# A change to a kernel

A Trainium2 kernel in raw Bass. Each change is traced through the code before it is run; then its result is given, and at the end why.

## The inputs

From the reference program:

~~~python
D_MODEL = 1024
BATCH = 1
SEQ = 1024
DEPTH = 2
N_MIXERS = 3
POOL_WINDOWS = (2, 4, 8, 16)
POOL_GROUPS = len(POOL_WINDOWS)
POOL_GROUP_DIM = D_MODEL // POOL_GROUPS
SGU_CHUNK = 128
SGU_WIDTH = D_MODEL
SGU_HEAD_DIM = 128
SGU_HEADS = SGU_WIDTH // SGU_HEAD_DIM
MLA_HEADS = 16
MLA_Q_LORA = 256
MLA_KV_LORA = 128
MLA_NOPE = 128
MLA_ROPE = 64
MLA_V = 128
ROPE_THETA = 10000.0
Q_BLOCK = 128
D_FF = 4 * D_MODEL
RMS_EPS = 1e-6
LN_EPS = 1e-5
MAX_POS_OFFSET = 4096
N_POOL_LAYERS = len(range(0, DEPTH, N_MIXERS))
N_SGU_LAYERS = len(range(1, DEPTH, N_MIXERS))
N_MLA_LAYERS = len(range(2, DEPTH, N_MIXERS))
DEPTH_2 = 1
GRID_W = 64
HEAD_DIM = 64
D_MIX = D_MODEL
A_HEADS = 8
A_KV_HEADS = 2
B_HEADS = 8
A_WIDTH = A_HEADS * HEAD_DIM
A_KV_WIDTH = A_KV_HEADS * HEAD_DIM
B_WIDTH = B_HEADS * HEAD_DIM
SPLITS = (A_WIDTH, A_KV_WIDTH, A_KV_WIDTH, A_WIDTH, B_WIDTH, B_WIDTH, B_WIDTH, B_WIDTH)
D_IN = sum(SPLITS)
AXIS_DIM = HEAD_DIM // 2
ROPE_PAIRS = AXIS_DIM // 2
def setup_inputs(seed=0):
    out = dict(first_inputs(seed))
    for name, value in second_inputs(seed + 1).items():
        if name != "x":
            out[name + "_2"] = value
    return out
def setup_inputs(seed=0):
    import zlib
    import numpy as np
    out = dict(_drawn_inputs(seed))
    spreads = {}
    factors = {'sgu_ln_g': 4.222,
     'sgu_ln_b': 8.0,
     'sgu_b_s': 2.808,
     'norm_gain_2': 8.0,
     'q_norm_a_2': 8.0,
     'k_norm_a_2': 8.0,
     'na_rpb_2': 35.89,
     'final_norm_gain_2': 7.776}
    for name, (base, spread) in spreads.items():
        noise = np.random.default_rng([zlib.crc32(name.encode()), seed]).standard_normal(out[name].shape)
        drawn = base * np.exp(spread * noise) if base else spread * noise
        out[name] = __import__('jax').numpy.asarray(drawn.astype(out[name].dtype))
    for name, factor in factors.items():
        out[name] = (out[name] * factor).astype(out[name].dtype)
    return out
~~~

## The kernel

This version passes the check below. Parts that the changes do not touch are left out, as marked.

~~~python
import concourse.bass as bass
import numpy as np
from concourse import mybir
F32 = mybir.dt.float32
F32R = mybir.dt.float32r
ALU = mybir.AluOpType
ACT = mybir.ActivationFunctionType
AX_X = mybir.AxisListType.X
P = 128
S = 1024
D = 1024
KT = D // P
NH = 2
H = S // NH
F = 4 * D
UC = 256
UNIT = KT * UC
CHUNKS = F // UC
FT = UC // P
MODS = 6 * KT
STAGES = 4
A_BANKS, D_BANKS = 2, 4
WINDOWS = (2, 4, 8, 16)
HD = 64
QT = S // P
GRID = 64
# ... lines 27 to 62 left out
    def add(self, **more):
        for name, k in more.items():
            self.n[name] += k
# ... lines 66 to 85 left out
def reach(eng, sem, count):
    if not isinstance(count, int) or count > 0:
        eng.wait_ge(sem, count)
def build(nc, x_in, cols_in, const_in, ada_w, pool_w, sgu_in, sgu_ws, sgu_bs, sgu_out, w1, w2,
          rope_in, mask_in, w_in2, rpb, w_out2, out):
    top = [(nc.sbuf_base + 31) // 32 * 32]
    def sb(name, shape, dt=F32, at=None):
        size = 4 * int(np.prod(shape[1:]))
        where = top[0] if at is None else at
        if at is None:
            top[0] += (size + 31) // 32 * 32
        assert where + size <= nc.sbuf_usable_end, name
        return nc.alloc_sbuf_tensor_at(name, shape, dt, offset=where)
    cols = sb("cols", [P, NCOLS])
    const = sb("const", [P, NCONST])
    ones = sb("ones", [P, P])
    epsc = sb("epsc", [P, 3])
    root = sb("root", [P, 1])
    c_act = sb("c_act", [P, KT])
    mod = sb("mod", [P, 2, MODS])
    gain = sb("gain", [P, 5, KT])
    pg = sb("pg", [P, KT])
    std = sb("std", [P, 4])
    std1 = sb("std1", [P, NH, 4])
# ... lines 110 to 113 left out
    X = sb("X", [P, KT, S])
    h_at = top[0]
    Hhi = sb("Hhi", [P, KT, S], F32R)
    Hlo = sb("Hlo", [P, KT, S], F32R)
    m_at = top[0]
    Mhi = sb("Mhi", [P, 2, FT, S], F32R)
    Mlo = sb("Mlo", [P, 2, FT, S], F32R)
    Whi = sb("Whi", [P, 2, UNIT], F32R)
    Wlo = sb("Wlo", [P, 2, UNIT], F32R)
    stage = sb("stage", [P, STAGES, UNIT])
    t_at = top[0]
# ... lines 125 to 129 left out
    acc_at = top[0] = t_at + 16 * S
    acc = sb("acc", [P, D])
    SUM2 = sb("SUM2", [P, H], at=m_at)
    Vhi = sb("Vhi", [P, 2, KT, P], F32R, at=t_at)
    Vlo = sb("Vlo", [P, 2, KT, P], F32R, at=t_at + 4 * 2 * S)
    ws = sb("ws", [P, KT, P], at=acc_at)
    bs = sb("bs", [P, KT, P])
    WShi = sb("WShi", [P, 2, P], F32R)
    WSlo = sb("WSlo", [P, 2, P], F32R)
    V = sb("V", [P, KT, D], at=m_at)
    bstat = sb("bstat", [P, KT, 2, 6], at=t_at)
# ... lines 141 to 159 stand in the diff
    QX = nc.dram_tensor("q_heads", (2, 16, HD, S), F32).ap()
    KX = nc.dram_tensor("k_heads", (2, 12, HD, S), F32).ap()
    VX = nc.dram_tensor("v_heads", (12, S, 2, HD), F32).ap()
    NF, NI = 14 * GRID, 9 * GRID
    BX = nc.dram_tensor("position_bias", (8, P, NF + NI), F32).ap()
    OH = sb("OH", [P, SLOTS, H], F32R, at=m_at)
    OL = sb("OL", [P, SLOTS, H], F32R, at=m_at + 4 * SLOTS * H)
    TA3 = sb("TA3", [P, 3, H], at=x_at + 20 * S)
    rope = sb("rope", [P, 2, S], at=acc_at)
# ... lines 169 to 183 left out
    PE_ = sb("probs", [P, 2, S], at=t_at)
# ... lines 185 to 193 left out
    PS_ALL = nc.alloc_psum_tensor("banks", [P, 8, H], F32)
    A, Dn, B6, B7 = PS_ALL[:, 0:2, :], PS_ALL[:, 2:6, :], PS_ALL[:, 6, :], PS_ALL[:, 7, :]
    SB_, TP, OB = PS_ALL[:, 0:4, :], PS_ALL[:, 4:6, :], PS_ALL[:, 6:8, :]
    def col(name):
        a, b = COLS[name]
        return cols[:, a:b]
    def con(name):
        a, b = CONST[name]
        return const[:, a:b]
    def half(hf):
        return slice(hf * H, (hf + 1) * H)
    def stats(hf):
        return (B6, A[:, 1, :])[hf]
    def pair_of(hf, v):
        return stats(hf)[:, 0:8].rearrange("p (t v) -> p v t", v=2)[:, v, :]
# ... lines 209 to 212 left out
    def adds(order, i):
        return sum(1 <= tile(order, n)[1] < KT - 1 for n in range(i + 1))
    def complete(order, hf):
# ... lines 216 to 225 stand in the diff
    cols_loaded, const_loaded = sem("cols_loaded"), sem("const_loaded")
    x_loaded = [sem(f"x_loaded{k}") for k in range(KT)]
    stage_in = [sem(f"stage_filled{i}") for i in range(STAGES)]
    unit_done = sem("unit_done")
    w_hi = sem("weight_hi")
    a_ready, a_free = sem("a_ready"), sem("a_free")
    d_ready, d_free = sem("d_ready"), sem("d_free")
    tb_ready = sem("tb_ready")
    ta_ready = sem("ta_ready")
    hi_done, lo_done = sem("hi_done"), sem("lo_done")
    sq_done, sum_done, stat_done = sem("square_done"), sem("sum_done"), sem("stat_done")
    g_sq_ready = sem("g_sq_ready")
    std_ready, both_ready, std1_ready = sem("std_ready"), sem("both_ready"), sem("std1_ready")
    x_rescaled = sem("x_rescaled")
    r1_own, r1_ready = sem("r1_own"), sem("r1_ready")
# ... lines 241 to 250 stand in the diff
    ws_loaded, ws_masked, bs_ready = sem("ws_loaded"), sem("ws_masked"), sem("bs_ready")
    x_stored, x_back, x_back_first = sem("x_stored"), sem("x_back"), sem("x_back_first")
    bs_own, row_sum = sem("bs_own"), sem("row_sum")
# ... lines 254 to 272 left out
    po_ready, out_done = sem("pooled_ready"), sem("out_done")
    def src_in(w, c):
        return w.rearrange("(k p) n -> p k n", p=P)[:, :, bass.ds(c * UC, UC)]
    def src_w2(l, c):
        return w2[l].rearrange("(q p) n -> p q n", p=P)[:, bass.ds(c * FT, FT), :]
    def src_ada(l, cc, q):
        return ada_w[l].rearrange("(k p) n -> p k n", p=P)[:, 2 * q:2 * q + 2, bass.ds(cc * D, D)]
# ... lines 280 to 297 left out
    def walk(eng, parts):
        do = {**dict.fromkeys(STEPS, nothing), **parts}
        T = Tally()
        def ada(l, cc, q):
            do["ada"](T, l, cc, q)
            T.add(u=1, ada=1)
        def mods(l, cc):
            do["mods"](T, l, cc)
            T.add(mod=1)
        def split(src, kind=None):
# ... lines 308 to 332 left out
        def count_norm(dual=False):
            T.add(q=2 * KT, s=0 if dual else 12, st=2 * KT if dual else 4, n=2)
        do["start"](T)
# ... lines 336 to 342 stand in the diff
                step("up", nxt, A4, par, first)
            def down(par, nxt, ahead=4):
                step("down", nxt, D16, mod[:, l, 5 * KT:6 * KT], par, ahead)
            def passes(first, count, with_ada):
                def body(i):
                    for half_pass in range(2):
                        c = 2 * (i + first) + half_pass
                        if with_ada:
                            ada(1, i, 2 * half_pass)
# ... lines 352 to 377 left out
        T.add(sp=1)
# ... lines 379 to 396 left out
        T.add(h=2 * KT)
# ... lines 398 to 405 left out
        T.add(sp=1)
        norm(4)
        ahead = [src_in(w_in2, c) for c in range(1, 13)] + [src_in(w_out2, c) for c in range(4)] + [LOADED] * 2
        for T.lead in range(2):
            do["ahead"](T, ahead[T.lead])
        T.lead = 2
# ... lines 412 to 416 left out
        T.add(c=-1)
        do["v_a"](T)
        T.add(a=2)
        do["vals"](T, 0, P, P)
        stores("vals", 0, P, P)
        T.add(c=1, d=8, o=8, ol=8)
# ... lines 423 to 443 left out
        T.add(h=2 * KT)
# ... lines 445 to 448 left out
        T.add(x=2 * KT)
# ... lines 450 to 452 left out
    def load_head(eng, T, kind, i, e, what, ahead=0):
# ... lines 454 to 470 left out
        if what == "q":
            src = QX[:, bass.ds(head, 1), :, :].rearrange("s h p n -> s (h p) n")
        else:
            src = KX["kh kl".split().index(what), bass.ds(kv, 1), :, :].broadcast_to([2, HD, S])
        for s in range(2):
            eng.dma_start(buffer[s * HD:(s + 1) * HD, e, :].bitcast(F32), src[s]).then_inc(qk_loaded[e], 16)
# ... lines 477 to 479 left out
    with block:
        @block.sync
        def _(sync):
            def load(T, src):
                if src is LOADED:
                    return
                s = (T.n["u"] + T.lead) % STAGES
                reach(sync, unit_done, T("u", 1 - STAGES + T.lead))
                sync.dma_start(stage[:, s, :].rearrange("p (a n) -> p a n", a=src.shape[1]),
                               src).then_inc(stage_in[s], 16)
            def start(T):
                sync.dma_start(cols[:], cols_in).then_inc(cols_loaded, 16)
            def opening(T):
                for k in range(KT):
# ... lines 494 to 506 stand in the diff
            def spill(T):
                if T("sp") == 1:
                    sync.wait_ge(x_back_first, 16 * FT)
                    sync.wait_ge(x_back, 16 * (KT - FT))
                for k in range(KT):
                    sync.wait_ge(d_free, T("d", KT + k + 1 - 16))
                    sync.dma_start(x_saved[k * P:(k + 1) * P, :], X[:, k, :]).then_inc(x_stored, 16)
            def spatial(T):
                sync.wait_ge(unit_done, T("u"))
                sync.wait_ge(mod_done, T("mod"))
# ... lines 517 to 519 left out
            def resplit(T):
                sync.wait_ge(x_stored, 16 * KT * T("sp"))
                for k in range(KT):
                    sync.wait_ge(lo_done, T("h", KT + k + 1))
                    sync.dma_start(X[:, k, :], x_saved[k * P:(k + 1) * P, :]).then_inc(x_back_first if k < FT else x_back, 16)
            def store(T, i, n_dma, lo, pairs):
# ... lines 526 to 528 left out
                for dst, src in pairs:
                    sync.dma_start(dst, src).then_inc(slot_stored[(T.n["o"] + i) % SLOTS], 16)
# ... lines 531 to 583 left out
            def position_bias(h):
                for par in range(2):
                    for row, n, at in ((1 - par, 14, 0), (3 - par, 9, NF)):
                        src = bass.AP(rpb.tensor, (h * 15 + row) * 127 + 63, [[127, n], [-1, GRID], [1, GRID]])
# ... lines 588 to 597 left out
            def finish(T):
                sync.wait_ge(d_free, T("d"))
                for hf in range(NH):
                    for k in range(KT):
                        reach(sync, x_scaled, T("x", KT * hf + k + 1 - 16))
                        sync.dma_start(out[k * P:(k + 1) * P, half(hf)], X[:, k, half(hf)]).then_inc(out_done, 16)
                sync.wait_ge(out_done, 16 * KT * NH)
# ... lines 605 to 609 left out
        def _(pool):
            def start(T):
                nc.gpsimd.memset(ones[:], 1.0).then_inc(set_ready, 1)
                nc.gpsimd.memset(epsc[:, 0:1], EPS).then_inc(set_ready, 1)
                nc.gpsimd.memset(epsc[:, 1:2], LN_EPS).then_inc(set_ready, 1)
                nc.gpsimd.memset(epsc[:, 2:3], EPS * EPS).then_inc(set_ready, 1)
                nc.gpsimd.memset(PH[:, :, 0:PAD], 0.0).then_inc(set_ready, 1)
                nc.gpsimd.memset(PS[:, :, 0:PAD], 0.0).then_inc(set_ready, 1)
                pool.wait_ge(set_ready, 6)
# ... lines 619 to 622 left out
            def add_squares(T, order, i):
# ... lines 624 to 627 left out
                pool.wait_ge(sq_done, T("q", i + 1))
# ... lines 629 to 635 left out
            def constant_term():
                pool.wait_ge(const_loaded, 16)
                pool.wait_ge(own_window, 4)
                nc.gpsimd.tensor_tensor(window[:], window[:], con("invc")[:, 15:64:16], ALU.mult).then_inc(own_window, 1)
                pool.wait_ge(own_window, 5)
                nc.gpsimd.tensor_tensor(window[:], window[:], ones[:, 0:4], ALU.subtract).then_inc(own_window, 1)
                pool.wait_ge(own_window, 6)
                pool.wait_ge(mod_done, 1)
                nc.gpsimd.tensor_tensor(shift[:].rearrange("p (g d) -> p g d", d=2),
# ... lines 645 to 693 stand in the diff
            def down(T, gate, par, ahead, then=None):
                if then not in (None, 4):
                    for i in range(2 * KT):
# ... lines 697 to 700 left out
            def heads(T, what, j, nf):
                if T.n["r"] == 0:
                    pool.wait_ge(lo_done, T("h"))
# ... lines 704 to 711 left out
            def spatial(T):
                pool.wait_ge(ws_loaded, 32)
                for h in range(KT):
                    nc.gpsimd.tensor_tensor(ws[:, h, :], ws[:, h, :], con("tri"), ALU.mult).then_inc(ws_masked, 1)
            def scale(T, u, kind):
                pool.wait_ge(rd_done, T("v", u + 1))
                pool.sem_inc(sums_seen, 1)
                row = PE_[:, u % 2, 0:width(kind, u)]
# ... lines 720 to 778 left out
        def _(act):
            def start(T):
                act.wait_ge(cols_loaded, 16)
                nc.scalar.activation(c_act[:], col("c"), ACT.Silu).then_inc(c_ready, 1)
            def split(T, src):
# ... lines 784 to 787 left out
                nc.scalar.activation(Whi[:, T.n["w"] % 2, :], stage[:, s, :], ACT.Copy).then_inc(w_hi, 1)
            def square(T, order, i, dual=False, flip=0):
# ... lines 790 to 801 left out
                nc.scalar.activation(SQ[:, i % 2, :], X[:, k ^ flip, half(hf)], ACT.Square).then_inc(sq_done, 1)
            def deviation(T, order, hf, dual=False):
                act.wait_ge(set_ready, 6)
                act.wait_ge(stat_done, T("st", complete(order, hf) if dual else 2 * hf + 2))
                reach(act, rstd_own, T("n", hf))
                if dual:
                    nc.scalar.activation(std1[:, hf, :], pair_of(hf, 0), ACT.Sqrt, scale=1.0 / D,
                                         bias=epsc[:, 0:1]).then_inc(std1_ready, 1)
                    act.wait_ge(both_ready, hf + 1)
                source = both[:] if dual else stats(hf)[:, 0:4]
                nc.scalar.activation(std[:], source, ACT.Sqrt, scale=1.0 / D,
                                     bias=epsc[:, 2:3] if dual else epsc[:, 0:1]).then_inc(std_ready, 1)
            def norm_hi(T, which, n):
                hf, k = n // KT, n % KT
                shift = 0.0 if which == 4 else mod[:, which // 2, (which % 2) * 3 * KT + k:(which % 2) * 3 * KT + k + 1]
                act.wait_ge(tb_ready, T("b", n + 1))
                nc.scalar.activation(Hhi[:, k, half(hf)], NB[:, n % 4, :], ACT.Identity, bias=shift).then_inc(hi_done, 1)
            def completed(T, order, i, at, then):
                act.wait_ge(d_free, at)
                square(T, order, i, then == 4, 6 if then == 1 else 0)
                if order == "down":
                    if i == 10:
                        deviation(T, order, 0, then == 4)
# ... lines 825 to 843 stand in the diff
                act.wait_ge(row_ready, cc + 1)
                act.wait_ge(unit_done, 4 * cc + 4)
                for h in range(2):
                    nc.scalar.activation((rows[0:1, cc, half(h)] if cc < 2 else row2[0:1, 0, half(h)]),
                                         row_bank(cc, h), ACT.Copy).then_inc(row_copied, 1)
# ... lines 849 to 877 stand in the diff
                for i in range(4 * j, 4 * j + 4):
                    completed(T, "project", i, i + 1, 1)
            def norm(T, which, order):
# ... lines 881 to 891 left out
            def project(T, j, gate, first, then=None):
                if j == 0 and then is not None:
                    act.wait_ge(set_ready, 6)
# ... lines 895 to 898 left out
            def up(T, par, first):
                for hf in range(NH):
                    for f in range(FT):
                        i = hf * FT + f
                        act.wait_ge(a_ready, T("a", i + 1))
                        if first and i == 0:
                            act.wait_ge(lo_done, T("h"))
                        reach(act, ta_ready, T("t", i - 1))
                        nc.scalar.activation(TB[:, i % 2, :], A[:, i % 2, :], ACT.Relu).then_inc(a_free, 1)
                        act.wait_ge(a_free, T("a", i + 1))
                        act.wait_ge(lo_done, T("h", i - 1))
                        nc.scalar.activation(TA[:, i % 2, :], TB[:, i % 2, :], ACT.Square).then_inc(ta_ready, 1)
                        act.wait_ge(ta_ready, T("t", i + 1))
                        nc.scalar.activation(Mhi[:, par, f, half(hf)], TA[:, i % 2, :], ACT.Copy).then_inc(hi_done, 1)
            def values(T, j):
                for i in range(KT):
                    act.wait_ge(a_ready, T("a", i + 1))
                    nc.scalar.activation(V[:, i, j * UC:(j + 1) * UC], A[:, i % 2, 0:UC], ACT.Gelu).then_inc(a_free, 1)
# ... lines 917 to 978 left out
            def plain(T, what, head):
                for i in range(4):
                    slot = slot_for(T, i)
                    act.wait_ge(d_ready, T("d", i + 1))
                    nc.scalar.activation(OH[:, slot, :], Dn[:, i, :], ACT.Copy,
                                         scale=HD ** -0.5 if what == "q" else 1.0).then_inc(out_hi, 1)
# ... lines 985 to 1007 left out
            def probs_hi(T, u, kind):
                for g, first, m in banks(width(kind, u)):
# ... lines 1010 to 1012 left out
                    nc.scalar.activation(probs_t(PTh, u, kind, first, m), TP[:, g, 0:m * P]
                                         .rearrange("p (k q) -> p k q", q=P), ACT.Copy).then_inc(th_done, 1)
            def lower_half(T, g):
                act.wait_ge(o_ready, T("vg", g + 1))
                reach(act, os_done, T("vg", g - 1))
                nc.scalar.activation(OT[0:HD, g % 2, :], OB[HD:P, g % 2, :], ACT.Copy).then_inc(ot_done, 1)
# ... lines 1019 to 1039 left out
        def _(dve):
# ... lines 1041 to 1043 left out
                instruction.then_inc(dve_own, 1)
                dve.wait_ge(dve_own, own[0])
            def start(T):
                dve.wait_ge(c_ready, 1)
# ... lines 1048 to 1054 stand in the diff
                if q == 0:
                    nc.vector.tensor_scalar(out=acc[:], in0=stage[:, s, 0:D], scalar1=c_act[:, 0:1], scalar2=None,
                                            op0=ALU.mult).then_inc(ada_half, 1)
                else:
                    nc.vector.scalar_tensor_tensor(out=acc[:], in0=stage[:, s, 0:D], scalar=c_act[:, 2 * q:2 * q + 1],
                                                   in1=acc[:], op0=ALU.mult, op1=ALU.add).then_inc(ada_half, 1)
                dve.wait_ge(ada_half, T("ada", 1))
                nc.vector.scalar_tensor_tensor(out=acc[:], in0=stage[:, s, D:2 * D],
                                               scalar=c_act[:, 2 * q + 1:2 * q + 2], in1=acc[:], op0=ALU.mult,
                                               op1=ALU.add).then_inc(unit_done, 1)
# ... lines 1065 to 1071 stand in the diff
                if first == 0:
                    dve.wait_ge(w_hi, T("w", 1 + w - T.n["w"]))
                at = slice(first * UNIT // 2, after * UNIT // 2)
                ins = nc.vector.tensor_tensor(Wlo[:, w % 2, at], stage[:, u % STAGES, at],
                                              Whi[:, w % 2, at].bitcast(F32), ALU.subtract)
                if after == 2:
                    ins.then_inc(unit_done, 1)
            def make_gain(T, which):
                if which == 4:
# ... lines 1081 to 1084 left out
                    nc.vector.tensor_tensor(gain[:, 4, :], col("final_g"), col("gain2"), ALU.mult).then_inc(gain_ready, 1)
                    return
                l, sc = which // 2, (which % 2) * 3 * KT + KT
                dve.wait_ge(mod_done, T("mod"))
# ... lines 1089 to 1091 left out
            def invert(T, hf, dual=False):
# ... lines 1093 to 1102 left out
                dve.wait_ge(std_ready, T("n", hf + 1))
                reach(dve, rstd_ready, T("n", hf))
                nc.vector.reciprocal(rstd[:], std[:]).then_inc(rstd_own, 1)
            def opening(T):
# ... lines 1107 to 1122 stand in the diff
                dve.wait_ge(set_ready, 6)
                dve.wait_ge(tb_ready, 2 * n + 2)
                for j in range(group + 1):
                    chained(nc.vector.tensor_tensor(PS[:, j % 2, PAD:], last[:, PAD:],
                                                    last[:, PAD - reach_back:PAD + S - reach_back], ALU.add))
                    last, reach_back = PS[:, j % 2, :], 2 * reach_back
                chained(nc.vector.scalar_tensor_tensor(out=PO[:, k, :], in0=last[:, PAD:],
                                                       scalar=1.0 / WINDOWS[group], in1=PH[:, n % 2, PAD:],
                                                       op0=ALU.mult, op1=ALU.subtract))
                chained(nc.vector.tensor_tensor(PF[:], last[:, PAD:PAD + 16],
                                                con("invc")[:, group * 16:(group + 1) * 16], ALU.mult))
                nc.vector.tensor_tensor(PO[:, k, 0:16], PF[:], PH[:, n % 2, PAD:PAD + 16],
                                        ALU.subtract).then_inc(po_ready, 1)
            def first_mods(count, *columns):
# ... lines 1137 to 1168 stand in the diff
                    dve.wait_ge(d_ready, i + 1)
                    nc.vector.scalar_tensor_tensor(out=X[:, k, half(hf)], in0=Dn[:, i % D_BANKS, :],
                                                   scalar=pg[:, k:k + 1], in1=X[:, k, half(hf)],
                                                   op0=ALU.mult, op1=ALU.add).then_inc(d_free, 1)
            def split_lo(T, i, out_lo, out_hi):
                dve.wait_ge(hi_done, T("h", i + 1))
                nc.vector.tensor_tensor(out_lo, TA[:, i % 2, :], out_hi.bitcast(F32),
                                        ALU.subtract).then_inc(lo_done, 1)
            def norm_scaled(T, which, n):
# ... lines 1178 to 1182 left out
                nc.vector.scalar_tensor_tensor(out=NB[:, n % 4, :], in0=X[:, k, half(hf)],
                                               scalar=gain[:, which, k:k + 1], in1=(B7, Dn[:, 0, :])[hf],
                                               op0=ALU.mult, op1=ALU.mult).then_inc(tb_ready, 1)
            def norm_lo(T, which, n):
                hf, k = n // KT, n % KT
                shift = 0.0 if which == 4 else mod[:, which // 2, (which % 2) * 3 * KT + k:(which % 2) * 3 * KT + k + 1]
                dve.wait_ge(hi_done, T("h", n + 1))
                nc.vector.scalar_tensor_tensor(out=Hlo[:, k, half(hf)], in0=NB[:, n % 4, :], scalar=shift,
                                               in1=Hhi[:, k, half(hf)].bitcast(F32), op0=ALU.add,
                                               op1=ALU.subtract).then_inc(lo_done, 1)
# ... lines 1193 to 1233 left out
            def spatial(T):
                dve.wait_ge(ws_loaded, 32)
                dve.wait_ge(row_sum, 1)
                for h in range(KT):
                    bank = (B6, B7)[h // 4]
# ... lines 1239 to 1264 left out
            def mix(T, j):
                for h in range(2):
                    head = 2 * j + h
                    for hf in range(NH):
# ... lines 1269 to 1272 left out
                        bank = Dn[:, i % D_BANKS, :]
# ... lines 1274 to 1374 left out
            def row_maxima(T, u, kind, n):
# ... lines 1376 to 1379 left out
                else:
# ... lines 1381 to 1387 left out
                    bank = SB_[:, 2 * (u % 2):2 * (u % 2) + 2, :].rearrange("p b n -> p (b n)")[:, 0:n]
# ... lines 1389 to 1451 left out
        def _(pe):
            def product(out_bank, hi_lo_w, hi_lo_x, start, stop):
                (whi, wlo), (xhi, xlo) = hi_lo_w, hi_lo_x
                nc.tensor.matmul(out_bank, whi, xhi, start=start, stop=False)
                nc.tensor.matmul(out_bank, whi, xlo, start=False, stop=False)
                return nc.tensor.matmul(out_bank, wlo, xhi, start=False, stop=stop)
            def weights(T, at):
                c = T.n["c"] % 2
                return Whi[:, c, at:at + P], Wlo[:, c, at:at + P]
            def start(T):
                pe.wait_ge(set_ready, 6)
            def ada(T, l, cc, q):
                pass
# ... lines 1465 to 1471 stand in the diff
                ins.then_inc(ada_sum, 1)
            def stat(T, hf, squares, start, stop, weights=None):
                rhs = ones[:, 0:1] if weights is None else weights
                n = rhs.shape[-1]
                for t in range(4):
                    ins = nc.tensor.matmul(stats(hf)[:, n * t:n * t + n], squares[:, t * P:(t + 1) * P], rhs,
# ... lines 1478 to 1482 left out
            def eighth(T, order, hf):
                i = complete(order, hf) - 1
                pe.wait_ge(sq_done, T("q", i + 1))
                stat(T, hf, SQ[:, i % 2, :], False, True)
            def both_stats(T, i):
                hf, k = tile("down", i)
                pe.wait_ge(sq_done, T("q", i + 1))
                pe.wait_ge(g_sq_ready, 2)
                stat(T, hf, SQ[:, i % 2, :], k == 0, k == KT - 1, g_sq[:, k, :])
            def spread(T, hf, bank):
                pe.wait_ge(rstd_own, T("n", hf + 1))
                if T.n["n"] == 0:
                    pe.wait_ge(const_loaded, 16)
                along_columns(bank).then_inc(rstd_ready, 1)
# ... lines 1497 to 1514 left out
            def ada_rows(u):
                cc, q = u // 4, u % 4
                if u == 0:
                    pe.wait_ge(c_ready, 1)
                if u == 8:
                    pe.wait_ge(x_std, 2)
                pe.wait_ge(stage_in[u % STAGES], 16 * (u // STAGES + 1))
                for k in range(2):
                    for h in range(2):
                        ins = nc.tensor.matmul(row_bank(cc, h), c_act[:, 2 * q + k:2 * q + k + 1],
                                               stage[:, u % STAGES, k * D + h * H:k * D + (h + 1) * H],
                                               start=q + k == 0, stop=q + k == 4)
                        if q == 3 and k == 1 and h == 0:
# ... lines 1528 to 1554 stand in the diff
                    both_stats(T, 15)
                else:
                    first_seven(T, order, 1)
                    eighth(T, order, 1)
                if order == "project":
                    pe.wait_ge(tb_ready, T("b"))
                    spread(T, 0, B7)
                spread(T, 1, Dn[:, 0, :])
            def pool_group(T, j):
                g = 3 - j
                for i in range(4):
# ... lines 1566 to 1594 stand in the diff
                    for f in range(FT):
                        i = hf * FT + f
                        reach(pe, a_free, T("a", i - A_BANKS + 1))
                        for k in range(KT):
                            if first and f == 0:
                                pe.wait_ge(lo_done, T("h", hf * KT + k + 1 - 2 * KT))
                            ins = product(A[:, i % A_BANKS, :], weights(T, k * UC + f * P),
                                          (Hhi[:, k, half(hf)], Hlo[:, k, half(hf)]), k == 0, k == KT - 1)
                        ins.then_inc(a_ready, 1)
            def down(T, gate, par, ahead, then=None):
                pe.wait_ge(unit_done, T("uc"))
                for hf in range(NH):
                    for k in range(KT):
                        i = hf * KT + k
                        reach(pe, d_free, T("d", i - D_BANKS + 1))
                        for f in range(FT):
                            if i == 0:
                                pe.wait_ge(lo_done, T("h", -ahead))
# ... lines 1613 to 1617 left out
            def spatial(T):
                pe.wait_ge(ws_masked, KT)
                pe.wait_ge(tb_ready, T("b"))
# ... lines 1621 to 1623 left out
            def values(T, j):
                pe.wait_ge(unit_done, T("uc"))
                c = T.n["c"] % 2
                for i in range(KT):
                    reach(pe, a_free, T("a", i - A_BANKS + 1))
                    for k in range(KT):
                        if j == 0:
                            pe.wait_ge(lo_done, T("h", KT * (i // 4) + k + 1 - 2 * KT))
# ... lines 1632 to 1713 left out
                        ins = nc.tensor.matmul(B6[:, t * P:(t + 1) * P], HX[:, t, :], con("ident"),
                                               start=True, stop=True)
# ... lines 1716 to 1730 left out
            def vals(T, head, at, n):
                pe.wait_ge(unit_done, T("uc"))
                c = T.n["c"] % 2
                for i in range(QT):
# ... lines 1735 to 1742 left out
                    tok, bank = slice(i * P, (i + 1) * P), Dn[:, i % D_BANKS, 0:n]
# ... lines 1744 to 1749 left out
            def scores(T, u, kind, n, before):
# ... lines 1751 to 1758 left out
                for at in range(0, n, H):
                    m = min(H, n - at)
                    bank = SB_[:, 2 * (u % 2) + at // H, 0:m]
# ... lines 1762 to 1772 left out
                        ins = nc.tensor.transpose(TP[:, g, k * P:(k + 1) * P], PE_[:, u % 2, a:a + P], con("ident"))
# ... lines 1774 to 1813 left out
def constants():
    ident = np.eye(P, dtype=np.float32)
# ... lines 1816 to 1826 left out
def rope_tables():
    t = np.arange(S)
    inv = np.float32(10000.0) ** (-np.arange(16, dtype=np.float32) * np.float32(2.0 / 32))
    row = (t // GRID).astype(np.float32)[:, None] * inv
# ... lines 1831 to 1876 left out
~~~

## The check

Each version is built for the chip and then run in the instruction-level simulator with its race detector on. The run must end, and the outputs must be finite and agree with the reference within bounds. A version can fail by a data race, a semaphore race, a deadlock, NaN or inf, wrong values, a read of memory that it has not written, or a refusal by the build. The simulator fills memory that was never written with NaN and refuses most reads of bytes that still belong to an earlier tile.

## Change 1, to the kernel above

~~~diff
--- before.py
+++ after.py
@@ -141,19 +141,16 @@
     mv = sb("mv", [P, KT, 2])
     vstd = sb("vstd", [P, KT])
     vrs = sb("vrs", [P, KT])
-    PW = sb("PW", [P, UNIT], at=acc_at)
+    PW = sb("PW", [P, UNIT], at=m_at + 32 * S)
     PO = sb("PO", [P, KT, S], at=h_at + 4 * KT * S)
-    XSQ = sb("XSQ", [P, 2, S], at=t_at)
+    XSQ = sb("XSQ", [P, 4, S], at=t_at)
     PAD = 16
     PH = sb("PH", [P, 2, PAD + S], at=m_at + 4 * H)
     PS = sb("PS", [P, 2, PAD + S], at=m_at + 4 * H + 8 * (PAD + S))
-    PG = sb("PG", [P, 2, S], at=m_at + 4 * H + 16 * (PAD + S))
+    PG = sb("PG", [P, KT, S], at=h_at)
     PF = sb("PF", [P, 16], at=m_at + 4 * H + 24 * (PAD + S) )
-    RS = sb("RS", [P, 2, H], at=m_at + 27200)
-    C3 = sb("C3", [P, KT, D], at=h_at)
     w_at = m_at + 32 * S
     rows = sb("rows", [1, 2, D], at=w_at + 4 * UNIT)
-    acc3 = sb("acc3", [P, D], at=w_at + 12 * UNIT)
     row2 = sb("row2", [1, 1, D], at=w_at + 12 * UNIT + 4 * D)
     window = sb("window", [P, 4])
     shift = sb("shift", [P, KT])
@@ -216,10 +213,10 @@
         return KT * (hf + 1) if order == "down" else 14 + 2 * hf
     def pooled_tile(n):
         return KT - 2 - n // 2 * 2 + n % 2
-    def pool_columns(cc):
-        return A[:, cc == 2, cc * KT:cc * KT + KT]
+    def mod_columns(cc):
+        return Dn[:, 0, cc * KT:cc * KT + KT] if cc < 2 else A[:, 0, cc * KT:cc * KT + KT]
     def row_bank(cc, h):
-        return PS_ALL[0:1, (2 + 2 * cc if cc < 2 else 6) + h, :]
+        return PS_ALL[0:1, (2, 4, 0)[cc] + h, :]
     def half_of(r):
         return r % 4 // 2 if r < 8 else r - 8
     sem = nc.alloc_semaphore
@@ -241,10 +238,10 @@
     rstd_own, rstd_ready = sem("rstd_own"), sem("rstd_ready")
     x_sum, x_std, x_rstd = sem("x_sum"), sem("x_std"), sem("x_rstd")
     row_ready, row_copied = sem("row_ready"), sem("row_copied")
-    c3_loaded, c3_scaled, c3_added = sem("c3_loaded"), sem("c3_scaled"), sem("c3_added")
+    x_paired, x_spread = sem("x_paired"), sem("x_spread")
     own_window, shift_ready = sem("own_window"), sem("shift_ready")
-    pooled_g, po_tail = sem("pooled_scaled"), sem("pooled_tail")
-    pool_w_loaded, pool_w_split = sem("pool_w_loaded"), sem("pool_w_split")
+    pooled_g = sem("pooled_scaled")
+    pool_w_loaded = sem("pool_w_loaded")
     ada_half, ada_sum, mod_done = sem("ada_half"), sem("ada_sum"), sem("mod_done")
     dve_own, c_ready, set_ready = sem("dve_own"), sem("c_ready"), sem("set_ready")
     gain_ready = sem("gain_ready")
@@ -336,7 +333,7 @@
         do["opening"](T)
         T.add(q=KT)
         do["pool"](T)
-        T.add(u=17, ada=4, mod=3, w=2, c=1, b=16, h=KT, g=1, d=16)
+        T.add(u=21, ada=8, mod=4, w=2, c=1, b=16, g=1, d=16)
         T.n["un"] = T.n["u"]
         def mlp(l, ada_passes):
             def up(par, nxt, first=False):
@@ -494,13 +491,10 @@
                     sync.dma_start(X[:, k, :], x_in[k * P:(k + 1) * P, :]).then_inc(x_loaded[k], 16)
                 sync.dma_start(const[:], const_in).then_inc(const_loaded, 16)
             def pool(T):
-                for u in range(17):
-                    if u == 4:
-                        for q in range(4):
-                            sync.dma_start(C3[:, 2 * q:2 * q + 2, :], src_ada(0, 3, q)).then_inc(c3_loaded, 16)
+                for u in range(21):
                     if u == 8:
                         sync.dma_start(PW[:].rearrange("p (a n) -> p a n", a=KT), src_pool).then_inc(pool_w_loaded, 16)
-                    src = src_in(w1[0], 0) if u == 12 else src_ada(0, u // 4 if u < 12 else 4, (u - u // 13) % 4)
+                    src = src_in(w1[0], 0) if u == 12 else src_ada(0, (u - u // 13) // 4, (u - u // 13) % 4)
                     reach(sync, unit_done, u + 1 - STAGES)
                     sync.dma_start(stage[:, u % STAGES, :].rearrange("p (a n) -> p a n", a=src.shape[1]),
                                    src).then_inc(stage_in[u % STAGES], 16)
@@ -645,49 +639,15 @@
                                         mod[:, 0, 0:KT].rearrange("p (g d) -> p g d", d=2),
                                         window[:].rearrange("p (g d) -> p g d", d=1).broadcast_to([P, 4, 2]),
                                         ALU.mult).then_inc(shift_ready, 1)
-            def pool_weights_lo():
-                pool.wait_ge(pool_w_loaded, 16)
-                pool.wait_ge(w_hi, 1)
-                nc.gpsimd.tensor_tensor(Wlo[:, 0, :], PW[:], Whi[:, 0, :].bitcast(F32),
-                                        ALU.subtract).then_inc(pool_w_split, 1)
-            def first_weights_lo():
-                pool.wait_ge(unit_done, 12)
-                pool.wait_ge(w_hi, 2)
-                nc.gpsimd.tensor_tensor(Wlo[:, 1, :], stage[:, 12 % STAGES, :], Whi[:, 1, :].bitcast(F32),
-                                        ALU.subtract).then_inc(unit_done, 1)
-            def pooled_lo(n):
-                k = pooled_tile(n)
-                pool.wait_ge(hi_done, n + 1)
-                nc.gpsimd.tensor_tensor(Hlo[:, k, :], PG[:, n % 2, :], Hhi[:, k, :].bitcast(F32),
-                                        ALU.subtract).then_inc(lo_done, 1)
-            def pool_pairs(n):
-                k = pooled_tile(n)
-                x = PH[:, n % 2]
-                pool.wait_ge(tb_ready, 2 * n + 2)
-                nc.gpsimd.tensor_tensor(PO[:, k, 1:S], x[:, PAD:PAD + S - 1], x[:, PAD + 1:PAD + S],
-                                        ALU.subtract).then_inc(po_tail, 1)
-                nc.gpsimd.tensor_tensor(PO[:, k, 0:1], x[:, PAD:PAD + 1], x[:, PAD:PAD + 1],
-                                        ALU.subtract).then_inc(po_ready, 1)
             def opening(T):
-                for k in range(1, KT):
-                    pool.wait_ge(c3_scaled, k + 1)
-                    reach(pool, c3_added, k - 1)
-                    nc.gpsimd.tensor_tensor(acc3[:], C3[:, 0, :] if k == 1 else acc3[:], C3[:, k, :],
-                                            ALU.add).then_inc(c3_added, 1)
+                for m in range(4):
+                    pool.wait_ge(sq_done, 2 * m + 2)
+                    at = 2 * m % 4
+                    nc.gpsimd.tensor_tensor(XSQ[:, at, :], XSQ[:, at, :], XSQ[:, at + 1, :], ALU.add).then_inc(x_paired, 1)
             def pool_step(T):
                 constant_term()
-                pool_weights_lo()
-                for n in range(6):
-                    pooled_lo(n)
-                pool_pairs(6)
-                squares_of(T, 0)
-                pool_pairs(7)
-                pooled_lo(6)
-                squares_of(T, 1)
-                pooled_lo(7)
-                first_weights_lo()
-                squares_of(T, 2)
-                squares_of(T, 3)
+                for j in range(4):
+                    squares_of(T, j)
             def squares_of(T, j):
                 for i in range(4 * j, 4 * j + 4):
                     add_squares(T, "project", i)
@@ -825,19 +785,17 @@
                     if i >= 14:
                         norm_hi(T, then, i - 14)
             def opening(T):
+                act.wait_ge(set_ready, 6)
+                nc.scalar.activation(root[:], epsc[:, 0:1], ACT.Sqrt)
                 for k in range(KT):
                     act.wait_ge(x_loaded[k], 16)
-                    reach(act, x_sum, 2 * k - 2)
-                    nc.scalar.activation(XSQ[:, k % 2, :], X[:, k, :], ACT.Square).then_inc(sq_done, 1)
-                act.wait_ge(set_ready, 6)
+                    if k >= 4:
+                        act.wait_ge(x_sum, 2 * (k // 2) - 2)
+                    nc.scalar.activation(XSQ[:, k % 4, :], X[:, k, :], ACT.Square).then_inc(sq_done, 1)
                 for hf in range(NH):
-                    act.wait_ge(x_sum, 2 * KT - 1 + hf)
-                    nc.scalar.activation(RS[:, hf, :], (B7, B6)[hf], ACT.Sqrt, scale=1.0 / D,
+                    act.wait_ge(x_sum, 7 + hf)
+                    nc.scalar.activation(std1[:, hf, :], stats(hf)[:, 0:4], ACT.Sqrt, scale=1.0 / D,
                                          bias=epsc[:, 0:1]).then_inc(x_std, 1)
-                act.wait_ge(c3_loaded, 16 * 4)
-                for k in range(KT):
-                    nc.scalar.activation(C3[:, k, :], C3[:, k, :], ACT.Copy,
-                                         scale=c_act[:, k:k + 1]).then_inc(c3_scaled, 1)
                 copy_row(0)
                 copy_row(1)
             def copy_row(cc):
@@ -849,29 +807,21 @@
             def scaled(n):
                 k = pooled_tile(n)
                 act.wait_ge(po_ready, n + 1)
-                reach(act, po_tail, n - 5)
-                reach(act, lo_done, n - 1)
-                nc.scalar.activation(PG[:, n % 2, :], PO[:, k, :], ACT.Identity, scale=gain[:, 0, k:k + 1],
+                nc.scalar.activation(PG[:, k, :], PO[:, k, :], ACT.Identity, scale=gain[:, 0, k:k + 1],
                                      bias=shift[:, k:k + 1]).then_inc(pooled_g, 1)
-                act.wait_ge(pooled_g, n + 1)
-                nc.scalar.activation(Hhi[:, k, :], PG[:, n % 2, :], ACT.Copy).then_inc(hi_done, 1)
             def pool(T):
-                act.wait_ge(pool_w_loaded, 16)
-                nc.scalar.activation(Whi[:, 0, :], PW[:], ACT.Copy).then_inc(w_hi, 1)
                 act.wait_ge(gain_ready, 1)
                 act.wait_ge(shift_ready, 1)
-                act.wait_ge(c3_added, KT - 1)
-                for n in range(6):
-                    if n == 4:
-                        copy_row(2)
+                for n in range(5):
+                    scaled(n)
+                copy_row(2)
+                for n in range(5, KT):
                     scaled(n)
                 squares_of(T, 0)
-                scaled(6)
-                squares_of(T, 1)
-                scaled(7)
                 act.wait_ge(stage_in[12 % STAGES], 16 * (12 // STAGES + 1))
                 act.wait_ge(mod_done, 2)
                 nc.scalar.activation(Whi[:, 1, :], stage[:, 12 % STAGES, :], ACT.Copy).then_inc(w_hi, 1)
+                squares_of(T, 1)
                 squares_of(T, 2)
                 squares_of(T, 3)
             def squares_of(T, j):
@@ -1048,7 +998,6 @@
             def ada(T, l, cc, q):
                 s = T.n["u"] % STAGES
                 if q == 0:
-                    dve.wait_ge(pool_w_split, 1)
                     reach(dve, ada_sum, T("mod"))
                 dve.wait_ge(stage_in[s], T.fill() * 16)
                 reach(dve, unit_done, T("u"))
@@ -1065,7 +1014,7 @@
             def mods(T, l, cc):
                 dve.wait_ge(ada_sum, T("mod", 1))
                 b = COLS[f"ada_b{l}"][0]
-                sums_of = pool_columns(4) if T.n["mod"] == 2 else B6[:, 0:KT]
+                sums_of = mod_columns(cc) if T.n["mod"] in (2, 3) else B6[:, 0:KT]
                 nc.vector.tensor_tensor(mod[:, l, bass.ds(cc * KT, KT)], sums_of,
                                         cols[:, bass.ds(cc * KT + b, KT)], ALU.add).then_inc(mod_done, 1)
             def weights_lo(T, u, w, first, after):
@@ -1107,16 +1056,22 @@
                 dve.wait_ge(const_loaded, 16)
                 for hf in range(NH):
                     dve.wait_ge(x_std, hf + 1)
-                    nc.vector.reciprocal(RS[:, hf, :], RS[:, hf, :]).then_inc(x_rstd, 1)
+                    nc.vector.reciprocal(std1[:, hf, :], std1[:, hf, :]).then_inc(x_rstd, 1)
             def normed(n):
                 k = pooled_tile(n)
-                for hf in range(NH):
-                    dve.wait_ge(x_rstd, hf + 1)
+                for hf, bank in enumerate((B7, B6)):
+                    dve.wait_ge(x_spread, hf + 1)
                     if n >= 2:
                         reach(dve, po_ready, n - 1)
                     nc.vector.scalar_tensor_tensor(out=PH[:, n % 2, PAD + hf * H:PAD + (hf + 1) * H],
-                                                   in0=X[:, k, half(hf)], scalar=0.5 if k < 2 else 1.0, in1=RS[:, hf, :],
+                                                   in0=X[:, k, half(hf)], scalar=0.5 if k < 2 else 1.0, in1=bank,
                                                    op0=ALU.mult, op1=ALU.mult).then_inc(tb_ready, 1)
+            def pooled_pair(n):
+                k, x = pooled_tile(n), PH[:, n % 2]
+                dve.wait_ge(tb_ready, 2 * n + 2)
+                nc.vector.tensor_tensor(PO[:, k, 1:S], x[:, PAD:PAD + S - 1], x[:, PAD + 1:PAD + S], ALU.subtract)
+                nc.vector.tensor_tensor(PO[:, k, 0:1], x[:, PAD:PAD + 1], x[:, PAD:PAD + 1],
+                                        ALU.subtract).then_inc(po_ready, 1)
             def pooled(n):
                 k = pooled_tile(n)
                 group, last, reach_back = k // 2, PH[:, n % 2, :], 1
@@ -1137,32 +1092,41 @@
                 dve.wait_ge(ada_sum, count)
                 for cc in columns:
                     at = slice(cc * KT, (cc + 1) * KT)
-                    ins = nc.vector.tensor_tensor(mod[:, 0, at], pool_columns(cc), col("ada_b0")[:, at], ALU.add)
+                    ins = nc.vector.tensor_tensor(mod[:, 0, at], mod_columns(cc), col("ada_b0")[:, at], ALU.add)
                 ins.then_inc(mod_done, 1)
             def pool(T):
                 for n in range(6):
                     normed(n)
                     pooled(n)
                     if n == 2:
-                        first_mods(1, 0, 1, 3)
+                        first_mods(1, 0, 1)
                         T.add(mod=1)
                         make_gain(T, 0)
                         T.add(mod=-1)
-                normed(6)
-                normed(7)
+                for n in (6, 7):
+                    normed(n)
+                    pooled_pair(n)
                 first_mods(2, 2)
                 dve.wait_ge(mod_done, 2)
                 chained(nc.vector.tensor_tensor(pg[:], mod[:, 0, 2 * KT:3 * KT], col("pool_scale"), ALU.mult))
-                for j in range(3):
-                    add_pooled(j)
+                add_pooled(0)
+                dve.wait_ge(unit_done, 12)
+                dve.wait_ge(w_hi, 1)
+                nc.vector.tensor_tensor(Wlo[:, 1, :], stage[:, 12 % STAGES, :], Whi[:, 1, :].bitcast(F32),
+                                        ALU.subtract).then_inc(unit_done, 1)
+                add_pooled(1)
                 T.add(u=13, mod=2)
-                for q in range(4):
-                    ada(T, 0, 4, q)
-                    T.add(u=1, ada=1)
-                    if q == 1:
-                        add_pooled(3)
-                mods(T, 0, 4)
-                T.add(u=-17, ada=-4, mod=-2)
+                for cc in (3, 4):
+                    for q in range(4):
+                        ada(T, 0, cc, q)
+                        T.add(u=1, ada=1)
+                        if cc == 4 and q == 1:
+                            add_pooled(3)
+                    mods(T, 0, cc)
+                    T.add(mod=1)
+                    if cc == 3:
+                        add_pooled(2)
+                T.add(u=-21, ada=-8, mod=-4)
             def add_pooled(j):
                 for i in range(4 * j, 4 * j + 4):
                     hf, k = i % 4 // 2, KT - 2 - 2 * j + i % 2
@@ -1465,7 +1429,7 @@
             def mods(T, l, cc):
                 pe.wait_ge(unit_done, T("u"))
                 reach(pe, mod_done, T("mod"))
-                sums_of = pool_columns(4) if T.n["mod"] == 2 else B6[:, 0:KT]
+                sums_of = mod_columns(cc) if T.n["mod"] in (2, 3) else B6[:, 0:KT]
                 for j in range(KT):
                     ins = nc.tensor.matmul(sums_of[:, j:j + 1], acc[:, j * P:(j + 1) * P], ones[:, 0:1],
                                            start=True, stop=True)
@@ -1528,27 +1492,33 @@
                             ins.then_inc(row_ready, 1)
                 ins.then_inc(unit_done, 1)
             def turn_rows(cc):
-                pe.wait_ge(row_copied, 2 * cc + 2)
+                pe.wait_ge(row_copied, 4 if cc < 2 else 6)
                 row = rows[0:1, cc] if cc < 2 else row2[0:1, 0]
                 for j in range(KT):
-                    ins = nc.tensor.matmul(pool_columns(cc)[:, j:j + 1], row[:, j * P:(j + 1) * P], ones[0:1, 0:1],
+                    ins = nc.tensor.matmul(mod_columns(cc)[:, j:j + 1], row[:, j * P:(j + 1) * P], ones[0:1, 0:1],
                                            start=True, stop=True)
                 return ins
             def opening(T):
-                for k in range(KT):
-                    pe.wait_ge(sq_done, k + 1)
+                for m in range(4):
+                    pe.wait_ge(x_paired, m + 1)
                     for hf in range(NH):
-                        nc.tensor.matmul((B7, B6)[hf], ones[:], XSQ[:, k % 2, half(hf)], start=k == 0,
-                                         stop=k == KT - 1).then_inc(x_sum, 1)
-                for u in range(9):
+                        for t in range(4):
+                            at = hf * H + t * P
+                            ins = nc.tensor.matmul(stats(hf)[:, t:t + 1], XSQ[:, 2 * m % 4, at:at + P], ones[:, 0:1],
+                                                   start=m == t == 0, stop=m == t == 3)
+                        ins.then_inc(x_sum, 1)
+                ada_rows(0)
+                pe.wait_ge(const_loaded, 16)
+                for hf, bank in enumerate((B7, B6)):
+                    pe.wait_ge(x_rstd, hf + 1)
+                    for t in range(4):
+                        ins = nc.tensor.matmul(bank[:, t * P:(t + 1) * P], std1[:, hf, t:t + 1].broadcast_to([P, P]),
+                                               con("ident"), start=True, stop=True)
+                    ins.then_inc(x_spread, 1)
+                for u in range(1, 9):
                     ada_rows(u)
                 turn_rows(0)
-                turn_rows(1)
-                pe.wait_ge(c3_added, KT - 1)
-                for j in range(KT):
-                    ins = nc.tensor.matmul(pool_columns(3)[:, j:j + 1], acc3[:, j * P:(j + 1) * P], ones[:, 0:1],
-                                           start=True, stop=True)
-                ins.then_inc(ada_sum, 1)
+                turn_rows(1).then_inc(ada_sum, 1)
             def norm(T, which, order):
                 if which == 4:
                     both_stats(T, 14)
@@ -1566,29 +1536,33 @@
                     hf, d, n = i // 2, i % 2, 4 * j + i
                     reach(pe, d_free, n - D_BANKS + 1)
                     for kk in range(2):
-                        pe.wait_ge(lo_done, 2 * j + kk + 1)
-                        ins = product(Dn[:, i, :], weights(T, (2 * g + kk) * 2 * P + d * P),
-                                      (Hhi[:, 2 * g + kk, half(hf)], Hlo[:, 2 * g + kk, half(hf)]),
-                                      kk == 0, kk == 1)
+                        pe.wait_ge(pooled_g, 2 * j + kk + 1)
+                        w = (2 * g + kk) * 2 * P + d * P
+                        ins = nc.tensor.matmul(Dn[:, i, :], PW[:, w:w + P], PG[:, 2 * g + kk, half(hf)],
+                                               start=kk == 0, stop=kk == 1)
                     ins.then_inc(d_ready, 1)
                     if n == 14:
-                        pe.wait_ge(mod_done, 2)
+                        pe.wait_ge(tb_ready, 2 * KT)
                         first_seven(T, "project", 0)
                     if n == 15:
                         eighth(T, "project", 0)
             def pool(T):
                 ada_rows(9)
-                pe.wait_ge(pool_w_split, 1)
-                pe.wait_ge(row_copied, 4)
+                pe.wait_ge(pool_w_loaded, 16)
+                pe.wait_ge(mod_done, 1)
                 pool_group(T, 0)
                 ada_rows(10)
                 ada_rows(11)
                 turn_rows(2).then_inc(ada_sum, 1)
-                for j in range(1, 4):
-                    pool_group(T, j)
+                pool_group(T, 1)
+                pool_group(T, 2)
                 T.add(u=17, mod=2)
+                mods(T, 0, 3)
+                T.add(u=-17, mod=-2)
+                pool_group(T, 3)
+                T.add(u=21, mod=3)
                 mods(T, 0, 4)
-                T.add(u=-17, mod=-2)
+                T.add(u=-21, mod=-3)
             def up(T, par, first=False):
                 pe.wait_ge(unit_done, T("uc"))
                 for hf in range(NH):
~~~

### Trace

**Step 1, hunks in order.**
- Buffers: PW moves from `acc_at` to `m_at + 32 * S`. XSQ goes to 4 slots at `t_at`. PG becomes KT tiles at `h_at`. RS, C3 and acc3 go.
- Banks: `mod_columns` uses bank 2 (cc 0, 1) or bank 0. `row_bank` uses banks 2/3, 4/5, 0/1.
- Semaphores: x_paired and x_spread arrive. c3_*, po_tail and pool_w_split go.
- walk: u 17→21, ada 4→8, mod 3→4, `h=KT` dropped, `w=2` kept.
- sync: 21 units, no C3 loads.
- gpsimd: pair sums replace the C3 sums, and the lo splits are gone.
- act: four-slot squares, std1 in place of RS, no PW or pooled Hhi copies.
- DVE: pair windows, the unit-12 lo split, ada for cc 3 and 4.
- PE: narrow statistics, spread, single-pass pool matmuls, two `mods`.

**Step 2, bytes.** UNIT is 2048, so a slot of Whi is 8192 bytes. Mhi and Mlo take 32*S bytes together, so PW lies exactly on Whi slot 0, `rows` on Whi slot 1, and `row2` in Wlo slot 1. XSQ is 4*1024*4 = 16384 = 16*S bytes and ends at `acc_at`. Does the `Whi[:, 1, :]` copy overwrite live rows? It follows `act.wait_ge(mod_done, 2)`. That needs ada_sum 2, which PE posts after turn_rows 0, 1 and 2. The DVE write of `Wlo[:, 1, :]` stands behind the same wait. Closed. PG covers Hhi and PO covers Hlo, which do not meet.

**Step 3, opening squares.** Slots are k%4. For k=4 act waits x_sum 2, meaning both halves of pair 0 are consumed. For k=6 it waits 4, for pair 1. Gpsimd sums slots at and at+1 after sq_done 2m+2, and PE waits x_paired m+1. Slot at+1 is read only by that sum, which precedes x_sum. On PE, `start=m == t == 0` fires once per bank. The PSUM page of the Trainium skill says first_mm clears the whole bank's bits, so columns 1..3 of the first round overwrite and later rounds add. x_sum reaches 8 and act waits 7 and 8. Sound.

**Step 4, banks.** stats(0) is bank 6 and stats(1) is bank 1. ada_rows(0) writes banks 2/3. The spread writes B7 after x_rstd 1 and B6 after x_rstd 2, both later than act's read of bank 6. ada_rows(8), into banks 0/1, waits x_std 2. turn_rows(0) into bank 2 waits row_copied 4, so banks 2 to 5 have been read. pool_group(0) reuses bank 2 after `pe.wait_ge(mod_done, 1)`. turn_rows(2) into bank 0 waits row_copied 6. At n == 14 first_seven rewrites B6 after `pe.wait_ge(tb_ready, 2 * KT)`, when DVE has read both spread banks for all 8 tiles. These all hold.

**Step 5, pair windows.** For n=6, k=0: PH holds half of the normalised x, and x[t-1]-x[t] is the window-2 mean minus x. Element 0 gives 0. The two DVE writes are disjoint and only the second posts po_ready. Does the first have to be complete by then? The first_mods loop also posts once for several ops, though that alone proves nothing. The VectorE page says the next op does not start until the pipe empties, and the queue is FIFO, so the earlier write precedes the later completion. Closed.

**Step 6, units and mods.** For u=13, (13-1)//4 = 3 with q=0; for u=20, 19//4 = 4 with q=3. unit_done counts 12 row units, then Wlo as 13, then eight ada units to 21. PE mods waits 17, then 21. mod_done runs 1, 2, 3, 4 and ada_sum 1..4; both walks see mod 2, then 3, selecting bank 0. DVE order is add_pooled 0, Wlo, 1, ada cc 3, add_pooled 2, ada cc 4 with add_pooled 3. PE's n=12 needs d_free 9, which add_pooled(2) supplies after mods(0,3). No cycle here. PG in Hhi is overwritten by norm_hi only in the norm after the pool stage, since the pool's squares use the order "project"; act has passed d_free 16 at its last square by then, when the pool matmuls have read every PG tile.

**Step 7, h tally.** pooled hi_done and lo_done increments are both removed, and `h=KT` leaves the tally. They agree.

**Step 8, w tally.** Which instructions raise w_hi in the pool stage? Before, there were two: `Whi[:, 0, :], PW[:], ACT.Copy).then_inc(w_hi, 1)` and the `Whi[:, 1, :]` copy. The first is deleted. The new DVE line agrees with a single increment: `dve.wait_ge(w_hi, 1)`. Yet walk still has `T.add(u=21, ada=8, mod=4, w=2, ...)`. The value 2 is also slot parity: act's split writes `Whi[:, T.n["w"] % 2, :]`, so the next split takes slot 0, opposite c=1.

Who waits on it? `dve.wait_ge(w_hi, T("w", 1 + w - T.n["w"]))`, with T(name, k) being the tally plus k as in the other uses, evaluates to 1 + w. For the first split after the pool, w=2, and the wait is for 3. Act has posted 1 in pool and 1 in that split, giving 2. In general split w needs w+1, while w_hi stands at w after that split's own copy.

**Step 9, can a later split fill the count?** Act would have to run one split ahead. That next split writes the other Whi slot, whose earlier contents PE is using; act's `up` meanwhile waits on lo_done, which DVE posts only after passing its own wait. The exact ordering inside the walk is in left-out lines. Even if act got ahead everywhere, the last split W-1 needs w_hi = W, while increments total W-1. No later copy exists to supply it. DVE then never posts unit_done for that unit, and PE waits on `T("uc")`. Tally's body is left out, but the unchanged definition matched two increments to w=2 in the passing code.

**Step 10, weighing.** The memory moves, banks and unit counts close. The missing w_hi increment is independent of schedule: DVE stops at a weight split, probably the first in the MLP, and act, PE and sync stall behind it. Forecast: a hang.

Verdict before the run: it deadlocks (chance of passing: 7 in 100).

### Result

The version deadlocked.

~~~text
DeadlockException: Deadlock detected!
simulate(): machine quiescent with 8 timeline(s) still parked — deadlock:
  Core 0: DVE waits for ACT, ACT waits for DVE.
  The program has branches, so an instruction said to be still to come may never run.
  Core 0: DVE is stuck at I-4925 (TensorTensor, kernel.py:1024): weight_hi (Sem115) is 2 and must be >= 3. ACT I-2196 (Activation, kernel.py:748) would add 1, but comes 12 instructions after I-2163, where ACT is stuck; 46 more instructions would add to it.
  Core 0: ACT is stuck at I-2163 (Activation, kernel.py:860): lo_done (Sem123) is 16 and must be >= 17. DVE I-4948 (TensorTensor, kernel.py:1139) would add 1, but comes 13 instructions after I-4925, where DVE is stuck; 135 more instructions would add to it.
  Core 0: SP is stuck at I-189 (DMACopy, kernel.py:485): unit_done (Sem114) is 21 and must be >= 22. DVE I-4925 (TensorTensor, kernel.py:1024) would add 1, but DVE is stuck at it; 55 more instructions would add to it.
  Core 0: PE is stuck at I-8806 (EventSemaphore, just before kernel.py:1434): unit_done (Sem114) is 21 and must be >= 26. DVE I-4925 (TensorTensor, kernel.py:1024) would add 1, but DVE is stuck at it; 55 more instructions would add to it.
  Core 0: PL is stuck at I-1224 (EventSemaphore, just before kernel.py:629): square_done (Sem124) is 24 and must be >= 26. ACT I-2449 (Activation, kernel.py:762) would add 1, but comes 150 instructions after I-2163, where ACT is stuck; 63 more instructions would add to it.
~~~

## Trying a fix

Step 8 found it: DVE stands at weight_hi 2, needing 3, and ACT's lo_done 16 against 17 follows from that. The pool stage owes a second w_hi post. Lowering `w=2` would flip slot parity, so two half copies post it, and DVE waits for both.

~~~diff
--- before.py
+++ after.py
@@ -821,5 +821,7 @@
                 act.wait_ge(stage_in[12 % STAGES], 16 * (12 // STAGES + 1))
                 act.wait_ge(mod_done, 2)
-                nc.scalar.activation(Whi[:, 1, :], stage[:, 12 % STAGES, :], ACT.Copy).then_inc(w_hi, 1)
+                for part in range(2):
+                    at = slice(part * UNIT // 2, (part + 1) * UNIT // 2)
+                    nc.scalar.activation(Whi[:, 1, at], stage[:, 12 % STAGES, at], ACT.Copy).then_inc(w_hi, 1)
                 squares_of(T, 1)
                 squares_of(T, 2)
@@ -1112,5 +1114,5 @@
                 add_pooled(0)
                 dve.wait_ge(unit_done, 12)
-                dve.wait_ge(w_hi, 1)
+                dve.wait_ge(w_hi, 2)
                 nc.vector.tensor_tensor(Wlo[:, 1, :], stage[:, 12 % STAGES, :], Whi[:, 1, :].bitcast(F32),
                                         ALU.subtract).then_inc(unit_done, 1)
~~~

The pool stage now posts w_hi twice, matching `w=2`, so split w finds w+1 after its own copy, and the next split still takes slot 0. DVE's wait for 2 covers both halves before it reads slot 1 and frees the stage slot. No byte range or other count moves. The remaining risk is a fault later in the MLP or second block that the deadlock hid, likely in tallies or aliased buffers there. Chance of passing: 80 in 100.

The patched version passed the check.

The run ends and its outputs agree with the reference, so every wait counted by the tally was met, and the check found no later fault. The patch rests on left-out lines for Tally's body and the order of the splits in walk; the message's 3 and this pass bear out the way step 8 read them. On a chip the patched version was not run. It cures the fault: both halves post real copies, and DVE still waits for the entire unit-12 copy, so no order is added and no overlap or part of change 1 is given up. The two hunks were tested only together.

## Why change 1 failed

The rule comes from the code: walk's hand-kept tally must equal the increments that the instructions post. Before change 1 the copy `nc.scalar.activation(Whi[:, 0, :], PW[:], ACT.Copy).then_inc(w_hi, 1)` supplied the second one that `w=2` counts; the change deletes it and keeps the tally. A chip would hang too, by the code: neither DVE nor act could pass its wait.

The trace in hindsight. Step 8 decided it and holds. Step 10's "probably the first in the MLP" is settled by unit_done, which still stands at the pool stage's 21.

Step 5 is false where it takes "the next op does not start until the pipe empties" as proof: the VectorE page of the Trainium skill adds that a next op which is not held starts earlier, and that the DRAIN is no data-visibility fence. Its closing on the two PO writes therefore rests on the FIFO queue alone. The patched version keeps those lines.

Step 9 left open how far act can run ahead, since the order inside walk is left out. The message settles it for this run: act stops at lo_done, waiting for DVE.

To carry over. When a change adds or deletes an instruction that posts a semaphore counted by a hand-kept tally, or edits the tally, recount the increments against it. Check this especially where the tally also chooses a buffer slot, and work out the first later wait that uses it.
